# A change to a kernel

A Trainium2 kernel in raw Bass. Each change is traced through the code before it is run; then its result is given, and at the end why.

## The inputs

From the reference program:

~~~python
D_MODEL = 1024
BATCH = 1
SEQ = 256
DEPTH = 2
CHUNK = 64
HEAD_DIM = 64
A_HEADS = 8
A_WIDTH = A_HEADS * HEAD_DIM
A_LEFT_CHUNKS = 8
A_BAND = (A_LEFT_CHUNKS + 1) * CHUNK
REL_CLIP = 256
POOL_WINDOWS = (2, 4, 8, 16)
POOL_GROUPS = 4
POOL_GROUP_DIM = 128
B_WIDTH = POOL_GROUPS * POOL_GROUP_DIM
C_HEADS = 4
C_QK_WIDTH = C_HEADS * 2 * HEAD_DIM
C_V_DIM = 2 * HEAD_DIM
C_WIDTH = C_HEADS * C_V_DIM
Q_BLOCK = 128
ROPE_THETA = 500000.0
ROPE_DIM = HEAD_DIM // 4
N_BRANCH = 3
IN_SIZES = [A_WIDTH] * 3 + [B_WIDTH] + [C_QK_WIDTH] * 2 + [C_WIDTH] + [D_MODEL] * N_BRANCH
D_IN = sum(IN_SIZES)
N_EXPERTS = 64
TOP_K = 8
N_GROUPS = 8
TOPK_GROUPS = 4
EXPERT_DIM = 256
ROUTED_SCALE = 2.5
DISPATCH_BLOCK = 128
DN_ALPHA = (2 * DEPTH) ** 0.25
DN_BETA = (8 * DEPTH) ** -0.25
LN_EPS = 1e-5
RMS_EPS = 1e-5
kernel_name = "hybrid_chunk_causal_moe_trunk"
_drawn_inputs = setup_inputs
def setup_inputs(seed: int = 0) -> dict:
    key = jax.random.key(seed)
    ks = jax.random.split(key, 24)
    L, D, E, F = DEPTH, D_MODEL, N_EXPERTS, EXPERT_DIM
    def nrm(k, shape, scale):
        return jax.random.normal(k, shape, jnp.float32) * scale
    return {
        "x": nrm(ks[0], (BATCH, SEQ, D), 1.0),
        "w_in": nrm(ks[1], (L, D, D_IN), D ** -0.5),
        "rel_bias": nrm(ks[2], (L, A_HEADS, 2 * REL_CLIP + 1), 0.2),
        "pool_w": nrm(ks[3], (L, POOL_GROUPS, POOL_GROUP_DIM, POOL_GROUP_DIM), POOL_GROUP_DIM ** -0.5),
        "pool_scale": 1.0 + nrm(ks[4], (L, B_WIDTH), 0.05),
        "lambda_q1": nrm(ks[5], (L, HEAD_DIM), 0.1),
        "lambda_k1": nrm(ks[6], (L, HEAD_DIM), 0.1),
        "lambda_q2": nrm(ks[7], (L, HEAD_DIM), 0.1),
        "lambda_k2": nrm(ks[8], (L, HEAD_DIM), 0.1),
        "subln_g": 1.0 + nrm(ks[9], (L, C_V_DIM), 0.05),
        "w_branch_a": nrm(ks[10], (L, A_WIDTH, D), A_WIDTH ** -0.5),
        "w_branch_b": nrm(ks[11], (L, B_WIDTH, D), B_WIDTH ** -0.5),
        "w_branch_c": nrm(ks[12], (L, C_WIDTH, D), C_WIDTH ** -0.5),
        "w_out": nrm(ks[13], (L, D, D), D ** -0.5 * DN_BETA),
        "ln1_g": 1.0 + nrm(ks[14], (L, D), 0.05),
        "ln1_b": nrm(ks[15], (L, D), 0.02),
        "router_w": nrm(ks[16], (L, D, E), D ** -0.5),
        "router_bias": nrm(ks[17], (L, E), 0.01),
        "expert_w_gate_up": nrm(ks[18], (L, E, D, 2 * F), D ** -0.5),
        "expert_w_down": nrm(ks[19], (L, E, F, D), F ** -0.5 * DN_BETA),
        "shared_w_gate_up": nrm(ks[20], (L, D, 2 * F), D ** -0.5),
        "shared_w_down": nrm(ks[21], (L, F, D), F ** -0.5 * DN_BETA),
        "ln2_g": 1.0 + nrm(ks[22], (L, D), 0.05),
        "ln2_b": nrm(ks[23], (L, D), 0.02),
    }
def setup_inputs(seed=0):
    import zlib
    import numpy as np
    out = dict(_drawn_inputs(seed))
    spreads = {}
    factors = {}
    for name, (base, spread) in spreads.items():
        noise = np.random.default_rng([zlib.crc32(name.encode()), seed]).standard_normal(out[name].shape)
        drawn = base * np.exp(spread * noise) if base else spread * noise
        out[name] = __import__('jax').numpy.asarray(drawn.astype(out[name].dtype))
    for name, factor in factors.items():
        out[name] = (out[name] * factor).astype(out[name].dtype)
    return out
~~~

## The kernel

This version passes the check below. Parts that the changes do not touch are left out, as marked.

~~~python
from contextlib import ExitStack
import concourse.bass as bass
from concourse import mybir
F32 = mybir.dt.float32
F32R = mybir.dt.float32r
BF16 = mybir.dt.bfloat16
I32 = mybir.dt.int32
ALU = mybir.AluOpType
ACT = mybir.ActivationFunctionType
AX = mybir.AxisListType.X
P = 128
D = 1024
KD = D // P
S = 256
TT = S // P
L = 2
CHUNK = 64
WIDTH = 512
KW = WIDTH // P
NE = 64
PAIRS = NE // 2
FE = 256
KF = FE // P
SLOTS = 64
USED = 56
ROUNDS = -(-S // USED)
GROUPS = 8
TOPK_GROUPS = 4
ROUTED_SCALE = 2.5
ALPHA = (2 * L) ** 0.25
LN_EPS = 1e-5
RMS_EPS = 1e-5
REL_CLIP = 256
NEG = -1e30
POOL_WINDOWS = (2, 4, 8, 16)
ROPE_THETA = 500000.0
ROPE_DIM = 16
CONST = {}
CONST_COLS = 0
# ... lines 40 to 43 left out
Z_BLOCKS = [("va", 1024), ("qa", 0), ("ka", 512), ("qc", 2048), ("kc", 2560), ("vc", 3072), ("ub", 1536),
            ("ga", 3584), ("ga", 4096), ("gb", 4608), ("gb", 5120), ("gc", 5632), ("gc", 6144)]
BLOCKS = ([("z", b) for b in range(9)] + [("branch", 0)] + [("z", 9), ("z", 10), ("branch", 1)]
          + [("z", 11), ("z", 12), ("branch", 2), ("out", 0), ("out", 1), ("shared_up", 0), ("shared_down", 0)])
NB = len(BLOCKS)
WBUFS = 3
UNITS = 8
def unit(i):
    return i // 4, (i % 4) // 2, i % 2
# ... lines 53 to 55 left out
    after = {
        5: sc(0), 6: sc(1), 7: tr(0) + sc(2), 8: [("pv", 0, 0)] + tr(1) + sc(3),
        9: [("pv", 1, 0)] + tr(2) + [("rope", 0, 0), ("rope", 0, 1)],
        10: [("pv", 2, 0)] + tr(3) + [("rope", 1, 0), ("rope", 1, 1)],
        11: [("pv", 3, 0)] + sc(4), 12: sc(5), 13: tr(4) + sc(6),
        14: [("pv", 4, 0)] + tr(5) + sc(7), 15: [("pv", 5, 0)] + tr(6), 16: [("pv", 6, 0)] + tr(7),
# ... lines 62 to 70 left out
PLAN = plan()
NT = len(PLAN)
INDEX = {task: n for n, task in enumerate(PLAN)}
RING = 4
CHUNKS = []
# ... lines 76 to 78 left out
NC = len(CHUNKS)
CHUNK_AT = {c: n for n, c in enumerate(CHUNKS)}
LAST_TASK = [("z", 2 * b + h, 0) if kind == "z" else ("branch", b, 2 * h + 1) for kind, b, h in CHUNKS]
AFTER_TASK = {task: n + WBUFS for n, task in enumerate(LAST_TASK) if n + WBUFS < NC}
def low_tasks():
    at = {}
    for task, n in AFTER_TASK.items():
        first = INDEX[task]
        last = first
        while last + 1 < NT and PLAN[last + 1][0] not in ("z", "branch"):
            last += 1
        inside = [PLAN[k] for k in range(first, last + 1) if PLAN[k][0] == "scores" and PLAN[k][2] == 1]
        long = [PLAN[k] for k in range(first, last + 1) if PLAN[k] == ("rms", 0, 0)]
        at[inside[0] if inside else long[0] if long else PLAN[last]] = n
    return at
LOW_AT = low_tasks()
assert len(LOW_AT) == len(AFTER_TASK)
BLOCK_OF_Z = {b: n for n, (kind, b) in enumerate(BLOCKS) if kind == "z"}
BLOCK_OF = {(kind, b): n for n, (kind, b) in enumerate(BLOCKS) if kind != "z"}
def build(nc, x, w_in, rel_bias, pool_w, pool_scale, lambda_q1, lambda_k1, lambda_q2, lambda_k2, subln_g,
# ... lines 99 to 101 left out
    with ExitStack() as ctx:
        def sb(name, shape, dt=F32):
            return ctx.enter_context(nc.sbuf_tensor(name, shape, dt))
        def sem(name):
            return ctx.enter_context(nc.semaphore(name))
# ... lines 107 to 111 left out
        pool_s_sb = sb("pool_s_sb", [P, L, KW])
        subln_sb = sb("subln_sb", [P, L])
        router_sb = sb("router_sb", [P, KD, NE])
        rbias_sb = sb("rbias_sb", [P, L, NE])
        before_b = sb("before_b", [P, P], BF16)
        ones_b = sb("ones_b", [P, P], BF16)
        gate_s = sb("gate_s", [P, 1])
        eps = sb("eps", [P, 2])
        nlam = sb("nlam", [P, L])
        lam_sum = sb("lam_sum", [P, L, 2])
        neg_max = sb("neg_max", [P, 2, 4])
        sums = sb("sums", [P, 2, 4])
        recips = sb("recips", [P, 2, 4])
# ... lines 125 to 133 left out
        over = sb("over", [P, ROUNDS - 1])
        count_i = sb("count_i", [P, L], I32)
        slot_of = sb("slot_of", [P, TT, ROUNDS * NE + 4])
        gate_f = sb("gate_f", [P, TT, NE])
        gate_parts = sb("gate_parts", [P, TT, NE, 2], F32R)
        picks = sb("picks", [P, TT, 2, 6], F32R)
        token_s = sb("token_s", [P, 1])
        onehot = sb("onehot", [P, 2, TT, 2 * P], F32R)
        xe_odd = sb("xe_odd", [P, KD, 4 * USED])
        onehot_t = sb("onehot_t", [P, S], F32R)
        hid = sb("hid", [P, FE])
        hid_t = sb("hid_t", [P, KF, P])
        def region(name, size):
            first = (nc.sbuf_base + 31) // 32 * 32
            sb(name, [P, size // 4])
            return lambda n, offset, shape, dt=F32: nc.alloc_sbuf_tensor_at(n, shape, dt, offset=first + offset)
        KB = 1024
        place = region("weights_region", 48 * KB)
        gu_a = place("gu_a", 0, [P, 2, KD, 2 * FE])
        dn_a = place("dn_a", 32 * KB, [P, 2, KF, D])
        w_hi = [place(f"w_hi{n}", 16 * n * KB, [P, KD, S], F32R) for n in range(WBUFS)]
# ... lines 155 to 210 left out
        banks = [ctx.enter_context(nc.psum_tensor(f"bank{n}", [P, 512], F32)) for n in range(8)]
        acc = [[banks[2 * t + h] for h in range(2)] for t in range(TT)]
        bank_shared = acc[0]
        bank_gather, bank_even, bank_odd, bank_t = banks[4:8]
        def const(name):
            a, b = CONST[name]
            return cst[:, a:b]
# ... lines 218 to 259 left out
        gates_ready = sem("gates_ready")
# ... lines 261 to 272 left out
        slots_turned = sem("slots_turned")
        gate_s_ready = sem("gate_s_ready")
        onehot_t_ready = sem("onehot_t_ready")
# ... lines 276 to 278 left out
        combined = sem("combined")
# ... lines 280 to 282 left out
        def at(l, task):
            n = l * NT + INDEX[task]
            return n, n % RING, n // RING
        def bank(l, task):
            return banks[4 + at(l, task)[1]]
        def wait_task(eng, l, task):
            eng.wait_ge(bank_ready, at(l, task)[0] + 1)
        def wait_evac(eng, l, task):
            _, b, uses = at(l, task)
            eng.wait_ge(bank_free[b], uses + 1)
        def free(ins, l, task):
            ins.then_inc(bank_free[at(l, task)[1]], 1)
        def more_rounds(eng, l):
            eng.wait_ge(count_ready, l + 1)
            more = eng.value_load(count_i[0:1, l:l + 1], min_val=0, max_val=ROUNDS - 1)
            return eng.snap(more).with_bounds(min_val=0, max_val=ROUNDS - 1)
        def x_tile(t, j):
            return t[:, 4 * (j % 2):4 * (j % 2) + 4, P * (j // 2):P * (j // 2) + P]
        def chunk_in(n):
            kind, b, h = CHUNKS[n]
            if kind == "z":
                return ring_w[:, BLOCK_OF_Z[b] % 2, :].rearrange("p (k n) -> p k n", k=KD)[:, :, S * h:S * h + S]
            return ring_w[:, BLOCK_OF[kind, b] % 2, :].rearrange("p (k n) -> p k n", k=KW)[:, :, WIDTH * h:WIDTH * h + WIDTH]
        def chunk_part(buffers, n):
            part = buffers[n % WBUFS][:]
            return part if CHUNKS[n][0] == "z" else part.rearrange("p (k a) n -> p k (a n)", k=KW)
        HALVES = PAIRS // 2
        TWELVE, LONG = 12, 2
        SHORT_FROM = 2 + TWELVE * LONG
        IN_LONG = SHORT_FROM // 3 + 1
        assert SHORT_FROM % 3 == 2 and SHORT_FROM % 2 == 0 and SHORT_FROM < PAIRS
        def short_steps(more):
            return more * HALVES + (HALVES - SHORT_FROM // 2)
        def short_loops(more):
            return more * (HALVES // 2) + (HALVES - SHORT_FROM // 2 - 1) // 2
        def loads_before(l, shorts, slot):
            return l * (IN_LONG - 1) if slot == 2 else l * IN_LONG + shorts
        def norm_std(act, l, which, t):
            act.wait_ge(var_ready, TT * (2 * l + which) + t + 1)
            nc.scalar.activation(std[:, t:t + 1], mean_var[:, t, 1:2], ACT.Sqrt,
                                 bias=eps[:, 0:1]).then_inc(std_ready, 1)
        def load_ln(eng, l, which):
            g, b = ((ln1_g, ln1_b), (ln2_g, ln2_b))[which]
            eng.dma_start(ln_gb[:, 0, :], g[l].partition_broadcast(P)).then_inc(ln_in, 16)
            eng.dma_start(ln_gb[:, 1, :], b[l].partition_broadcast(P)).then_inc(ln_in, 16)
        def load_bias(eng, l):
            head = 2 * REL_CLIP + 1
            rows = bass.AP(tensor=rel_bias.tensor, offset=rel_bias.offset + l * 8 * head + REL_CLIP - P + 1,
                           ap=[[1, P], [head, 8], [1, S]])
            eng.dma_start(bias_rev, rows).then_inc(bias_in, 16)
        def load_params(eng, l):
            eng.dma_start(router_sb[:], router_w[l].rearrange("(p k) e -> p k e", k=KD)).then_inc(params_in, 16)
            eng.dma_start(pool_w_sb[:], pool_w[l].rearrange("g c d -> c g d")).then_inc(params_in, 16)
        block = ctx.enter_context(nc.Block())
        @block.sync
        def _(sp):
# ... lines 339 to 375 left out
            def load_up(l, slot, pair, experts=(0, 2)):
                if slot == 2 and experts == (0, 2):
                    for e in range(2):
                        load_up(l, slot, pair, (e, e + 1))
                    return
                a, b = experts
                sp.dma_start(gu[slot][:, a:b], expert_w_gate_up[l, bass.ds(2 * pair + a, b - a)]
                             .rearrange("e (p k) n -> p e k n", k=KD)).then_inc(gu_in[slot], 16)
            def load_down(l, slot, pair):
                sp.dma_start(dn[slot], expert_w_down[l, bass.ds(2 * pair, 2)]
                             .rearrange("e (p k) n -> p e k n", k=KF)).then_inc(dn_in[slot], 16)
            def load_after(l, slot, pair, used):
                sp.wait_ge(up_done, used)
                sp.sem_inc(loads_cleared, 1)
                load_up(l, slot, pair)
                sp.wait_ge(y_done, 2 * used)
                sp.sem_inc(loads_cleared, 1)
                load_down(l, slot, pair)
            def load_consts():
                sp.dma_start(cst[:, P:], consts[:, P:CONST["before"][0]]).then_inc(const_in, 16)
                sp.dma_start(before_in, consts[:, CONST["before"][0]:]).then_inc(const_in, 16)
            def load_smalls():
                for l in range(L):
                    for n, vec in enumerate((lambda_q1, lambda_k1, lambda_q2, lambda_k2)):
                        sp.dma_start(lam_in[:, l, n, :], vec[l].partition_broadcast(P)).then_inc(small_in, 16)
                    sp.dma_start(rbias_sb[:, l, :], router_bias[l].partition_broadcast(P)).then_inc(small_in, 16)
                    with nc.allow_non_contiguous_dma(reason="a few hundred words, once"):
                        sp.dma_start(pool_s_sb[:, l], pool_scale[l].rearrange("(g p) -> p g", p=P)).then_inc(small_in, 16)
                        sp.dma_start(subln_sb[:, l:l + 1], subln_g[l].rearrange("(p a) -> p a", a=1)).then_inc(small_in, 16)
            start = 0
            for l in range(L):
# ... lines 407 to 439 left out
                if l + 1 < L:
                    sp.wait_ge(up_done, 2 * start + SHORT_FROM - 2)
                    for n in range(2):
                        load_block(l + 1, n)
# ... lines 444 to 453 left out
        def _(pool):
            for l in range(L):
                pool.wait_ge(bias_in, 16 * (l + 1))
                pool.memset(bias_rev[0:CHUNK, :, 0:CHUNK], NEG).then_inc(bias_masked, 1)
                for task in PLAN:
# ... lines 459 to 463 left out
                    W = P * (qt + 1)
# ... lines 465 to 470 left out
                    else:
                        ins.then_inc(scaled, 1)
                        pool.wait_ge(scaled, l * 4 + i - 3)
                        pool.tensor_tensor(p[:, 0::2, :], p[:, 0::2, :], p[:, 1::2, :], ALU.add).then_inc(probs_ready, 1)
        @block.scalar
        def _(act):
            def split_high(l, n):
                kind, b, h = CHUNKS[n]
                block = BLOCK_OF_Z[b] if kind == "z" else BLOCK_OF[kind, b]
                if (l, n) == (0, 0):
                    act.wait_ge(first_in, 16)
                elif h == 0 or (l, n) == (0, 1):
                    act.wait_ge(block_in[block % 2], 16 * (l * (NB // 2) + block // 2 + 1))
                nc.scalar.copy(chunk_part(w_hi, n), chunk_in(n)).then_inc(w_hi_ready, 1)
            def x_high(l, j):
                task = ("xt", 0, j)
                wait_task(act, l, task)
                nc.scalar.copy(x_tile(x_hi, j),
                               bank(l, task)[:].rearrange("p (c n) -> p c n", c=4)).then_inc(x_hi_ready, 1)
            start = 0
            for l in range(L):
# ... lines 492 to 575 left out
                if l + 1 < L:
                    load_params(act, l + 1)
                def gather_out(m, q, half):
                    act.wait_ge(gathered, 4 * m + q + 1)
                    nc.scalar.copy(xe_t[half][:, 2 * q:2 * q + 2, :],
                                   bank_gather[:, 0:8 * USED].rearrange("p (c n) -> p c n", c=2)).then_inc(xe_ready, 1)
                def pair_step(n, odd, following=None, half=0, last=False):
                    bank_up, bank_other = (bank_even, bank_odd)[::-1 if odd else 1]
                    if last and odd and l + 1 < L:
                        split_high(l + 1, 2)
                    act.wait_ge(up_done, n + 1)
                    nc.scalar.activation(hid[:], bank_up[:, 0:FE], ACT.Silu).then_inc(silu_ready, 1)
                    if last and not odd and l + 1 < L:
                        split_high(l + 1, 0)
                        split_high(l + 1, 1)
                    if following is not None:
                        for q in (2 * odd, 2 * odd + 1):
                            gather_out(following, q, half)
                    for h in range(2):
                        act.wait_ge(y_done, 2 * n + h + 1)
                        nc.scalar.copy(y_hi[:, 512 * h:512 * h + 512], (bank_other, bank_up)[h][:]).then_inc(y_hi_ready, 1)
                for q in range(4):
                    gather_out(start, q, 0)
# ... lines 599 to 619 left out
        def _(dve):
            steps = [0]
            def step(ins):
                ins.then_inc(dve_step, 1)
                steps[0] += 1
            def settle():
                dve.wait_ge(dve_step, steps[0])
            v = nc.vector
            def setup():
                dve.wait_ge(x_in[0], 32)
                dve.wait_ge(const_in, 32)
                v.tensor_copy(before_b[:], before_in).then_inc(setup_done, 1)
                v.tensor_copy(ones_b[:], const("ones")).then_inc(setup_done, 1)
                v.tensor_copy(picks[:, :, :, 4:6], const("token").unsqueeze(2).unsqueeze(3).to_broadcast([P, TT, 2, 2])
                              ).then_inc(setup_done, 1)
                v.memset(eps[:, 0:1], LN_EPS).then_inc(setup_done, 1)
                v.memset(slot_of[:, :, ROUNDS * NE:], -float(S)).then_inc(setup_done, 1)
                v.memset(eps[:, 1:2], RMS_EPS).then_inc(setup_done, 1)
                dve.wait_ge(setup_done, 6)
            def first_low():
                dve.wait_ge(w_hi_ready, 1)
                lo, full, hi = chunk_part(w_lo, 0), chunk_in(0), chunk_part(w_hi, 0)
                for c in range(2):
                    ks = slice(KW * c, KW * c + KW)
                    v.tensor_tensor(lo[:, ks, :], full[:, ks, :], hi[:, ks, :].bitcast(F32),
                                    ALU.subtract).then_inc((first_low_ready, w_lo_ready)[c], 1)
            def split_low(l, n):
                dve.wait_ge(w_hi_ready, NC * l + n + 1)
                v.tensor_tensor(chunk_part(w_lo, n), chunk_in(n), chunk_part(w_hi, n).bitcast(F32),
                                ALU.subtract).then_inc(w_lo_ready, 1)
            def lambda_sums():
                dve.wait_ge(small_in, 16 * 7 * L)
                for l in range(L):
                    step(v.tensor_tensor(lam_in[:, l, 0::2, :], lam_in[:, l, 0::2, :], lam_in[:, l, 1::2, :], ALU.mult))
                    step(v.tensor_scalar(subln_sb[:, l:l + 1], subln_sb[:, l:l + 1], 1.0 - lambda_init[l], None, ALU.mult))
                settle()
                for l in range(L):
                    ins = v.tensor_reduce(lam_sum[:, l, :], lam_in[:, l, 0::2, :], AX, ALU.add)
                    if l < L - 1:
                        step(ins)
                ins.then_inc(lam_ready, 1)
            def lambdas():
                dve.wait_ge(lam_exp, 1)
                step(v.tensor_tensor(nlam[:], lam_sum[:, :, 1], lam_sum[:, :, 0], ALU.subtract))
                settle()
                for l in range(L):
                    step(v.tensor_scalar(nlam[:, l:l + 1], nlam[:, l:l + 1], -lambda_init[l], None, ALU.add))
            def x_low(l, j):
                task = ("xt", 0, j)
                dve.wait_ge(x_hi_ready, 4 * l + j + 1)
                free(v.tensor_tensor(x_tile(x_lo, j), bank(l, task)[:].rearrange("p (c n) -> p c n", c=4),
                                     x_tile(x_hi, j).bitcast(F32), ALU.subtract), l, task)
# ... lines 672 to 686 left out
            def norm_apply(l, which, t):
                    k = 2 * l + which
                    row = x_tok[:, t, :]
                    dve.wait_ge(ln_in, 32 * (k + 1))
                    dve.wait_ge(var_ready, TT * k + t + 1)
                    step(v.scalar_tensor_tensor(out=row, in0=row, scalar=mean_var[:, t, 0:1], in1=ln_gb[:, 0, :],
                                                op0=ALU.subtract, op1=ALU.mult))
                    dve.wait_ge(std_ready, TT * k + t + 1)
                    step(v.reciprocal(rstd[:, t:t + 1], std[:, t:t + 1]))
                    settle()
                    v.scalar_tensor_tensor(out=row, in0=row, scalar=rstd[:, t:t + 1], in1=ln_gb[:, 1, :],
                                           op0=ALU.mult, op1=ALU.add).then_inc(ln_done, 1)
            def pool_windows(l):
                wait_evac(dve, l, ("z", 12, 0))
# ... lines 701 to 768 left out
            def ranks(l):
                task = ("rank", 0, 0)
                b = bank(l, task)
                wait_task(dve, l, task)
                step(v.tensor_tensor(slot_of[:, :, 0:NE], b[:, 0:TT * NE].rearrange("p (t e) -> p t e", t=TT), sel[:],
                                     ALU.mult))
                free(v.tensor_reduce(count_f[:], b[:, TT * NE:(TT + 1) * NE], AX, ALU.max), l, task)
                settle()
                step(v.tensor_tensor(slot_of[:, :, 0:NE], slot_of[:, :, 0:NE], choice[:], ALU.add))
                settle()
            def gating(l):
                step(v.tensor_tensor(score[:], score[:], sel[:], ALU.mult))
                settle()
                step(v.tensor_reduce(wsum[:], score[:], AX, ALU.add))
                settle()
                step(v.reciprocal(wsum[:], wsum[:]))
                settle()
                for t in range(TT):
                    step(v.tensor_scalar(gate_f[:, t, :], score[:, t, :], wsum[:, t:t + 1], ROUTED_SCALE,
                                         ALU.mult, ALU.mult))
                settle()
                step(v.tensor_copy(gate_parts[:, :, :, 0], gate_f[:]))
                settle()
                step(v.tensor_tensor(gate_parts[:, :, :, 1], gate_f[:], gate_parts[:, :, :, 0].bitcast(F32), ALU.subtract))
                settle()
            def later_rounds(l):
                wait_evac(dve, l, ("rank", 0, 0))
                step(v.tensor_tensor(over[:], count_f[:, 0:1].to_broadcast([P, ROUNDS - 1]), const("rounds"), ALU.is_gt))
                settle()
                step(v.tensor_reduce(count_f[:], over[:], AX, ALU.add))
                settle()
                v.tensor_scalar(count_i[:, l:l + 1], count_f[:], 0.0, None, ALU.add).then_inc(count_ready, 1)
                for r in range(1, ROUNDS):
                    step(v.tensor_scalar(slot_of[:, :, r * NE:(r + 1) * NE], slot_of[:, :, 0:NE], float(-USED * r), None,
                                         ALU.add))
                settle()
            def slots(col, half):
                iota = const("iota").unsqueeze(1).unsqueeze(1).to_broadcast([P, TT, 4, SLOTS])
                rank = slot_of[:, :, bass.ds(col, 4)].unsqueeze(3).to_broadcast([P, TT, 4, SLOTS])
                v.tensor_tensor(onehot[:, half].rearrange("p t (e c) -> p t e c", e=4), rank, iota,
                                ALU.is_equal).then_inc(s_ready, 1)
            def gates(col):
                for u in range(2):
                    v.tensor_copy(picks[:, :, u, 0:4].rearrange("p t (e a) -> p t e a", e=2),
                                  gate_parts[:, :, bass.ds(col + 2 * u, 2), :]).then_inc(gates_ready, 1)
            start = 0
            for l in range(L):
                for task in PLAN:
# ... lines 817 to 836 left out
                    elif kind == "scores":
                        branch, qt, g = unit(i)
                        W = P * (qt + 1)
# ... lines 840 to 853 left out
                        if j == 1:
                            wait_evac(dve, l, ("scores", i, 0))
                            wait_evac(dve, l, task)
                            v.tensor_reduce(neg_max[:, i % 2, :], probs[i % 2][:, :, 0:W], AX, ALU.max,
                                            negate=True).then_inc(max_ready, 1)
                            if task in LOW_AT:
                                split_low(l, LOW_AT[task])
# ... lines 861 to 883 left out
                    elif kind == "rope":
# ... lines 885 to 894 left out
                        wait_evac(dve, l, task)
                        v.tensor_tensor(raw, plain, turned, ALU.add).then_inc(rope_ready, 1)
                    elif kind == "pool":
                        wait_task(dve, l, task)
# ... lines 899 to 950 left out
                        dve.wait_ge(shared_up_done, 2 * (l + 1))
                        dve.wait_ge(sh_silu_ready, l + 1)
                        v.tensor_tensor(sh_t, sh_silu, bank_shared[1][:].rearrange("p (c n) -> p c n", c=2),
                                        ALU.mult).then_inc(sh_ready, 1)
                    if task == ("rank", 0, 0):
                        ranks(l)
                        slots(0, 0)
                        gating(l)
                        gates(0)
                        later_rounds(l)
                        slots(4, 1)
                def pair_step(n, odd, combined_before, following=None, half=0):
                    bank_up, bank_other = (bank_even, bank_odd)[::-1 if odd else 1]
                    dve.wait_ge(slots_turned, n + 1)
                    for e in range(2):
                        rows = slice(SLOTS * e, SLOTS * e + SLOTS)
                        v.tensor_reduce(gate_s[rows, :], bank_t[rows, 2 * e:2 * e + 2], AX, ALU.add).then_inc(gate_s_ready, 1)
                    v.tensor_copy(token_s[:], bank_t[:, 4:5]).then_inc(gate_s_ready, 1)
                    if following is not None:
                        slots(4 * (following + 1), half)
                        gates(4 * (following & (HALVES - 1)))
                    dve.wait_ge(gate_s_ready, 3 * n + 3)
                    dve.wait_ge(silu_ready, n + 1)
                    v.scalar_tensor_tensor(out=hid[:], in0=hid[:], scalar=gate_s[:, 0:1], in1=bank_up[:, FE:2 * FE],
                                           op0=ALU.mult, op1=ALU.mult).then_inc(hid_ready, 1)
                    dve.wait_ge(hid_turned, n + 1)
                    v.tensor_copy(hid_t[:], bank_up[:, 0:FE].rearrange("p (k n) -> p k n", k=KF)).then_inc(hid_t_ready, 1)
                    if combined_before is not None:
                        dve.wait_ge(combined, combined_before)
                    v.tensor_scalar(onehot_t[:], const("tokens"), token_s[:, 0:1], None, ALU.is_equal).then_inc(onehot_t_ready, 1)
                    for h in range(2):
                        dve.wait_ge(y_hi_ready, 2 * n + h + 1)
                        part = slice(512 * h, 512 * h + 512)
                        v.tensor_tensor(y_lo[:, part], (bank_other, bank_up)[h][:], y_hi[:, part].bitcast(F32),
                                        ALU.subtract).then_inc(y_ready, 1)
                for n in range(2):
                    pair_step(2 * start + n, n, 2 * start - l + 1 if n else None, 1 if n else None, 0)
                with dve.Fori(0, LONG) as i:
                    for u in range(TWELVE):
                        n = 2 * start + TWELVE * i + 2 + u
                        pair_step(n, u % 2, n - l, TWELVE // 2 * i + 2 + u // 2 if u % 2 else None, (1 + u // 2) % 2)
                more = more_rounds(dve, l)
                with dve.Fori(0, short_loops(more)) as i:
                    for u in range(4):
                        n = 2 * start + 4 * i + SHORT_FROM + u
                        pair_step(n, u % 2, n - l, 2 * i + SHORT_FROM // 2 + 1 + u // 2 if u % 2 else None, (1 + u // 2) % 2)
                start = start + more * HALVES + HALVES
                for u in range(2):
                    n = 2 * start - 2 + u
                    pair_step(n, u, n - l)
                    if u == 0 and l + 1 < L:
                        for c in range(WBUFS):
                            split_low(l + 1, c)
                norm_stats(l, 1, 0)
                norm_apply(l, 1, 0)
                norm_stats(l, 1, 1)
# ... lines 1007 to 1011 left out
        def _(pe):
            mm = nc.tensor.matmul
            def acquire(l, task):
                n, b, uses = at(l, task)
                if uses:
                    pe.wait_ge(bank_free[b], uses)
            def block_ready(l, n):
                pe.wait_ge(block_in[n % 2], 16 * (l * (NB // 2) + n // 2 + 1))
            def slot_of_block(n, k):
                return ring_w[:, n % 2, :].rearrange("p (k n) -> p k n", k=k)
            def route_tile(l, t):
                for g in (2 * t, 2 * t + 1):
                    wait_evac(pe, l, ("xt", 1, g))
                for k in range(KD):
                    ins = mm(bank(l, ("router", 0, 0))[:, NE * t:NE * t + NE], x_t[:, k, P * t:P * t + P],
                             router_sb[:, k, :], start=(k == 0), stop=(k == KD - 1))
                return ins
            def shared_up(half, t):
                weights = slot_of_block(BLOCK_OF["shared_up", 0], KD)
                tokens = slice(P * t, P * t + P)
                for c in range(2):
                    col = FE * half + P * c
                    for k in range(KD):
                        ins = mm(bank_shared[half][:, S * c + P * t:S * c + P * t + P], weights[:, k, col:col + P],
                                 x_t[:, k, tokens], start=(k == 0), stop=(k == KD - 1))
                return ins
# ... lines 1038 to 1057 left out
            for l in range(L):
                for task in PLAN:
# ... lines 1060 to 1101 left out
                    elif kind == "scores":
                        branch, qt, g = unit(i)
                        W = P * (qt + 1)
# ... lines 1105 to 1121 left out
                    elif kind == "pv":
# ... lines 1123 to 1125 left out
                        if i in (0, 4):
                            first = 0 if branch == 0 else 10
                            wait_evac(pe, l, ("z", first, 0))
                            wait_evac(pe, l, ("z", first + 1, 0))
                        for m in range(4 if branch == 0 else 2):
                            for kt in range(qt + 1):
# ... lines 1132 to 1174 left out
                    elif kind == "rank":
# ... lines 1176 to 1178 left out
                        mm(b[:, 0:NE], before_b[:], sel_b[:, 0, :], start=True, stop=True)
                        mm(b[:, NE:2 * NE], ones_b[:], sel_b[:, 0, :], start=True, stop=False)
                        mm(b[:, NE:2 * NE], before_b[:], sel_b[:, 1, :], start=False, stop=True)
                        mm(b[:, 2 * NE:3 * NE], ones_b[:], sel_b[:, 0, :], start=True, stop=False)
                        ins = mm(b[:, 2 * NE:3 * NE], ones_b[:], sel_b[:, 1, :], start=False, stop=True)
                    ins.then_inc(bank_ready, 1)
                    if l and task in (("xt", 0, 1), ("xt", 0, 3)):
# ... lines 1186 to 1192 left out
                        shared_up(0, 0)
                    elif task == ("xt", 1, 3):
                        shared_up(1, 0)
                    elif kind == "router":
                        for half in range(2):
                            shared_up(half, 1).then_inc(shared_up_done, 1)
                def gather(m, q, half):
                    if q == 0:
                        pe.wait_ge(s_ready, m + 1 + l)
                    if q:
                        pe.wait_ge(xe_ready, 4 * m + q)
                    for c in range(2):
                        k = 2 * q + c
                        for t in range(TT):
                            for part in (xg_hi, xg_lo):
                                picked = onehot[:, half, t, :].rearrange("p (e s) -> p e s", e=4)[:, :, 0:USED]
                                ins = mm(bank_gather[:, 4 * USED * c:4 * USED * c + 4 * USED], part[:, t, k, :], picked,
                                         start=(t == 0 and part is xg_hi), stop=(t == TT - 1 and part is xg_lo))
                    ins.then_inc(gathered, 1)
                def down_shared(t, h):
                    n = BLOCK_OF["shared_down", 0]
                    for k in range(KF):
                        ins = mm(acc[t][h][:], sh_t[:, k, P * t:P * t + P],
                                 ring_w[:, n % 2, D * k + 512 * h:D * k + 512 * h + 512],
                                 start=(k == 0), stop=(k == KF - 1))
                    return ins
                def combine(half, last=False):
                    for t in range(TT):
                        for part in (y_hi, y_lo):
                            ins = mm(acc[t][half][:], onehot_t[:, P * t:P * t + P], part[:, 512 * half:512 * half + 512],
                                     start=False, stop=True, skip_group_check=True)
                        if last:
                            ins.then_inc(acc_done, 1)
                    return ins
                def pair_step(n, m, half, first, odd, slot, loads, last=False):
                    bank_up, bank_other = (bank_even, bank_odd)[::-1 if odd else 1]
                    cols = slice(P * odd, P * odd + P)
                    pe.wait_ge(gates_ready, 2 * m + 2)
                    if not first:
                        pe.wait_ge(onehot_t_ready, n)
                    for t in range(TT):
                        ins = mm(bank_t[:, 0:6], onehot[:, half, t, cols], picks[:, t, odd, :], start=(t == 0), stop=(t == TT - 1))
                    ins.then_inc(slots_turned, 1)
                    pe.wait_ge(gu_in[slot], (32 if slot == 2 else 16) * loads)
                    if not first:
                        pe.wait_ge(y_ready, 2 * n - 1)
                    for k in range(KD):
                        if not odd and k % 2 == 0:
                            pe.wait_ge(xe_ready, 4 * m + k // 2 + 1)
                        for e in range(2):
                            c = USED * (2 * odd + e)
                            ins = mm(bank_up[SLOTS * e:SLOTS * e + USED, :], xe_t[half][:, k, c:c + USED],
                                     gu[slot][:, e, k, :], start=(k == 0), stop=(k == KD - 1))
                    ins.then_inc(up_done, 1)
                    if not last:
                        gather(m + 1, 2 * odd, 1 - half)
                    if not first:
                        pe.wait_ge(y_ready, 2 * n)
                        combine(0)
                    pe.wait_ge(hid_ready, n + 1)
                    for k in range(KF):
                        ins = nc.tensor.transpose(bank_up[:, P * k:P * k + P], hid[:, k::KF], ident)
                    ins.then_inc(hid_turned, 1)
                    if not last:
                        gather(m + 1, 2 * odd + 1, 1 - half)
                    if not first:
                        combine(1).then_inc(combined, 1)
                    pe.wait_ge(hid_t_ready, n + 1)
                    pe.wait_ge(dn_in[slot], 16 * loads)
                    for h in range(2):
                        for k in range(KF):
                            for e in range(2):
                                ins = mm((bank_other, bank_up)[h][SLOTS * e:SLOTS * e + SLOTS, :],
                                         hid_t[:, k, SLOTS * e:SLOTS * e + SLOTS],
                                         dn[slot][:, e, k, 512 * h:512 * h + 512], start=(k == 0), stop=(k == KF - 1))
                        ins.then_inc(y_done, 1)
                by_bank = {at(l, task)[1]: task for task in PLAN}
                pe.wait_ge(xg_hi_ready, TT * (l + 1))
                pe.wait_ge(xg_lo_ready, TT * (l + 1))
                wait_evac(pe, l, by_bank[0])
                block_ready(l, BLOCK_OF["shared_down", 0])
                for q in range(4):
                    gather(start, q, 0)
                    if q == 0:
                        pe.wait_ge(sh_ready, l + 1)
                    ins = down_shared(q // 2, q % 2)
                ins.then_inc(shared_down, 1)
                for b in range(1, RING):
                    wait_evac(pe, l, by_bank[b])
                for n in range(2):
                    pair_step(2 * start + n, start, 0, n == 0, n, n, loads_before(l, shorts, n) + 1)
                with pe.Fori(0, LONG) as i:
                    for u in range(TWELVE):
                        slot = (2 + u) % 3
                        pair_step(2 * start + TWELVE * i + 2 + u, start + TWELVE // 2 * i + 1 + u // 2, (1 + u // 2) % 2, False,
                                  u % 2, slot, loads_before(l, shorts, slot) + TWELVE // 3 * i + (2 + u) // 3 + 1)
                more = more_rounds(pe, l)
                with pe.Fori(0, short_loops(more)) as i:
                    for u in range(4):
                        pair_step(2 * start + 4 * i + SHORT_FROM + u, 2 * i + start + SHORT_FROM // 2 + u // 2, (1 + u // 2) % 2,
                                  False, u % 2, u % 2, loads_before(l, shorts, u % 2) + 2 * i + u // 2 + IN_LONG + 1)
                shorts = shorts + short_steps(more)
                start = start + more * HALVES + HALVES
                for u in range(2):
                    pair_step(2 * start - 2 + u, start - 1, 1, False, u, u, loads_before(l + 1, shorts, u), last=True)
                pe.wait_ge(onehot_t_ready, 2 * start)
                pe.wait_ge(y_ready, 4 * start)
                combine(0, last=True)
                combine(1, last=True)
def _constants():
    import numpy as np
    c = np.zeros((P, CONST_COLS), np.float32)
    def put(name, value):
        a, b = CONST[name]
        c[:, a:b] = value
    p = np.arange(P)
    half = ROPE_DIM // 2
# ... lines 1310 to 1337 left out
_INS = ["x", "w_in", "rel_bias", "pool_w", "pool_scale", "lambda_q1", "lambda_k1", "lambda_q2", "lambda_k2",
        "subln_g", "w_branch_a", "w_branch_b", "w_branch_c", "w_out", "ln1_g", "ln1_b", "router_w", "router_bias",
        "expert_w_gate_up", "expert_w_down", "shared_w_gate_up", "shared_w_down", "ln2_g", "ln2_b"]
def kernel(**inputs):
# ... lines 1342 to 1347 left out
    for name in _INS:
        a = _np.ascontiguousarray(inputs[name])
        arrays[f"in_{name}"] = a
        args.append(nc.dram_tensor(f"in_{name}", a.shape, _mybir.dt.from_np(a.dtype), kind="ExternalInput").ap())
    table = _constants()
    arrays["in_consts"] = table
    args.append(nc.dram_tensor("in_consts", table.shape, _mybir.dt.from_np(table.dtype), kind="ExternalInput").ap())
    args.append([0.8 - 0.6 * float(_np.exp(-0.3 * l)) for l in range(L)])
    args.append(nc.dram_tensor("out_0", (1, S, D), _mybir.dt.float32, kind="ExternalOutput").ap())
# ... lines 1357 to 1360 left out
~~~

## The check

Each version is built for the chip and then run in the instruction-level simulator with its race detector on. The run must end, and the outputs must be finite and agree with the reference within bounds. A version can fail by a data race, a semaphore race, a deadlock, NaN or inf, wrong values, a read of memory that it has not written, or a refusal by the build. The simulator fills memory that was never written with NaN and refuses most reads of bytes that still belong to an earlier tile. The race detector takes semaphore waits and drains, with what follows from them, as order. Queue order serves between TensorE's matmuls and transposes, except in the row-tile case below; on another engine it does not order a compute instruction's write after an earlier compute instruction's read, whatever the distance. It also counts as data races, when nothing orders them, two engines on one PSUM bank and 32-partition quadrant, reads included; two matmuls from different row tiles of one tiling mode into one bank and quadrant; and two Pool instructions in which different Q7 cores both read or both write the same 16 partitions, the cores being counted from each operand's start partition. A wait on an engine's compute instruction covers its earlier compute instructions. Most reads of SBUF or PSUM bytes last written under another tensor's name are refused, padding included.

## Change 1, to the kernel above

~~~diff
--- before.py
+++ after.py
@@ -115,7 +115,7 @@
         rbias_sb = sb("rbias_sb", [P, L, NE])
         before_b = sb("before_b", [P, P], BF16)
         ones_b = sb("ones_b", [P, P], BF16)
-        gate_s = sb("gate_s", [P, 1])
+        gate_s = sb("gate_s", [P, 2])
         eps = sb("eps", [P, 2])
         nlam = sb("nlam", [P, L])
         lam_sum = sb("lam_sum", [P, L, 2])
@@ -137,8 +137,8 @@
         gate_f = sb("gate_f", [P, TT, NE])
         gate_parts = sb("gate_parts", [P, TT, NE, 2], F32R)
         picks = sb("picks", [P, TT, 2, 6], F32R)
-        token_s = sb("token_s", [P, 1])
-        onehot = sb("onehot", [P, 2, TT, 2 * P], F32R)
+        token_s = sb("token_s", [P, 2])
+        onehot = sb("onehot", [P, TT, 2 * P], F32R)
         xe_odd = sb("xe_odd", [P, KD, 4 * USED])
         onehot_t = sb("onehot_t", [P, S], F32R)
         hid = sb("hid", [P, FE])
@@ -802,10 +802,10 @@
                     step(v.tensor_scalar(slot_of[:, :, r * NE:(r + 1) * NE], slot_of[:, :, 0:NE], float(-USED * r), None,
                                          ALU.add))
                 settle()
-            def slots(col, half):
+            def slots(col):
                 iota = const("iota").unsqueeze(1).unsqueeze(1).to_broadcast([P, TT, 4, SLOTS])
                 rank = slot_of[:, :, bass.ds(col, 4)].unsqueeze(3).to_broadcast([P, TT, 4, SLOTS])
-                v.tensor_tensor(onehot[:, half].rearrange("p t (e c) -> p t e c", e=4), rank, iota,
+                v.tensor_tensor(onehot[:].rearrange("p t (e c) -> p t e c", e=4), rank, iota,
                                 ALU.is_equal).then_inc(s_ready, 1)
             def gates(col):
                 for u in range(2):
@@ -954,50 +954,57 @@
                                         ALU.mult).then_inc(sh_ready, 1)
                     if task == ("rank", 0, 0):
                         ranks(l)
-                        slots(0, 0)
+                        slots(0)
                         gating(l)
                         gates(0)
                         later_rounds(l)
-                        slots(4, 1)
-                def pair_step(n, odd, combined_before, following=None, half=0):
-                    bank_up, bank_other = (bank_even, bank_odd)[::-1 if odd else 1]
-                    dve.wait_ge(slots_turned, n + 1)
+                def picked(m, group, behind=True):
+                    dve.wait_ge(slots_turned, m + 1)
+                    if behind:
+                        dve.wait_ge(onehot_t_ready, 2 * m)
+                    got = bank_t[:, 0:12].rearrange("p (u n) -> p u n", u=2)
                     for e in range(2):
                         rows = slice(SLOTS * e, SLOTS * e + SLOTS)
-                        v.tensor_reduce(gate_s[rows, :], bank_t[rows, 2 * e:2 * e + 2], AX, ALU.add).then_inc(gate_s_ready, 1)
-                    v.tensor_copy(token_s[:], bank_t[:, 4:5]).then_inc(gate_s_ready, 1)
-                    if following is not None:
-                        slots(4 * (following + 1), half)
-                        gates(4 * (following & (HALVES - 1)))
-                    dve.wait_ge(gate_s_ready, 3 * n + 3)
+                        v.tensor_reduce(gate_s[rows, :], got[rows, :, 2 * e:2 * e + 2], AX, ALU.add).then_inc(gate_s_ready, 1)
+                    v.tensor_copy(token_s[:], got[:, :, 4]).then_inc(gate_s_ready, 1)
+                    slots(4 * (group + 1))
+                    gates(4 * ((group + 1) & (HALVES - 1)))
+                def pair_step(n, m, odd, combined_before, following=None):
+                    bank_up, bank_other = (bank_even, bank_odd)[::-1 if odd else 1]
+                    dve.wait_ge(gate_s_ready, 3 * m + 3)
                     dve.wait_ge(silu_ready, n + 1)
-                    v.scalar_tensor_tensor(out=hid[:], in0=hid[:], scalar=gate_s[:, 0:1], in1=bank_up[:, FE:2 * FE],
+                    v.scalar_tensor_tensor(out=hid[:], in0=hid[:], scalar=gate_s[:, odd:odd + 1], in1=bank_up[:, FE:2 * FE],
                                            op0=ALU.mult, op1=ALU.mult).then_inc(hid_ready, 1)
                     dve.wait_ge(hid_turned, n + 1)
                     v.tensor_copy(hid_t[:], bank_up[:, 0:FE].rearrange("p (k n) -> p k n", k=KF)).then_inc(hid_t_ready, 1)
                     if combined_before is not None:
                         dve.wait_ge(combined, combined_before)
-                    v.tensor_scalar(onehot_t[:], const("tokens"), token_s[:, 0:1], None, ALU.is_equal).then_inc(onehot_t_ready, 1)
+                    v.tensor_scalar(onehot_t[:], const("tokens"), token_s[:, odd:odd + 1], None, ALU.is_equal).then_inc(onehot_t_ready, 1)
                     for h in range(2):
                         dve.wait_ge(y_hi_ready, 2 * n + h + 1)
                         part = slice(512 * h, 512 * h + 512)
                         v.tensor_tensor(y_lo[:, part], (bank_other, bank_up)[h][:], y_hi[:, part].bitcast(F32),
                                         ALU.subtract).then_inc(y_ready, 1)
+                    if following is not None:
+                        picked(m + 1, following)
+                picked(start, 0, behind=l > 0)
                 for n in range(2):
-                    pair_step(2 * start + n, n, 2 * start - l + 1 if n else None, 1 if n else None, 0)
+                    pair_step(2 * start + n, start, n, 2 * start - l + 1 if n else None, 1 if n else None)
                 with dve.Fori(0, LONG) as i:
                     for u in range(TWELVE):
                         n = 2 * start + TWELVE * i + 2 + u
-                        pair_step(n, u % 2, n - l, TWELVE // 2 * i + 2 + u // 2 if u % 2 else None, (1 + u // 2) % 2)
+                        following = TWELVE // 2 * i + 2 + u // 2
+                        pair_step(n, start + following - 1, u % 2, n - l, following if u % 2 else None)
                 more = more_rounds(dve, l)
                 with dve.Fori(0, short_loops(more)) as i:
                     for u in range(4):
                         n = 2 * start + 4 * i + SHORT_FROM + u
-                        pair_step(n, u % 2, n - l, 2 * i + SHORT_FROM // 2 + 1 + u // 2 if u % 2 else None, (1 + u // 2) % 2)
+                        following = 2 * i + SHORT_FROM // 2 + 1 + u // 2
+                        pair_step(n, start + following - 1, u % 2, n - l, following if u % 2 else None)
                 start = start + more * HALVES + HALVES
                 for u in range(2):
                     n = 2 * start - 2 + u
-                    pair_step(n, u, n - l)
+                    pair_step(n, start - 1, u, n - l)
                     if u == 0 and l + 1 < L:
                         for c in range(WBUFS):
                             split_low(l + 1, c)
@@ -1196,7 +1203,7 @@
                     elif kind == "router":
                         for half in range(2):
                             shared_up(half, 1).then_inc(shared_up_done, 1)
-                def gather(m, q, half):
+                def gather(m, q):
                     if q == 0:
                         pe.wait_ge(s_ready, m + 1 + l)
                     if q:
@@ -1205,10 +1212,17 @@
                         k = 2 * q + c
                         for t in range(TT):
                             for part in (xg_hi, xg_lo):
-                                picked = onehot[:, half, t, :].rearrange("p (e s) -> p e s", e=4)[:, :, 0:USED]
+                                picked = onehot[:, t, :].rearrange("p (e s) -> p e s", e=4)[:, :, 0:USED]
                                 ins = mm(bank_gather[:, 4 * USED * c:4 * USED * c + 4 * USED], part[:, t, k, :], picked,
                                          start=(t == 0 and part is xg_hi), stop=(t == TT - 1 and part is xg_lo))
                     ins.then_inc(gathered, 1)
+                    if q == 3:
+                        pe.wait_ge(gates_ready, 2 * (m + l) + 2)
+                        for u in range(2):
+                            for t in range(TT):
+                                ins = mm(bank_t[:, 6 * u:6 * u + 6], onehot[:, t, P * u:P * u + P], picks[:, t, u, :],
+                                         start=(t == 0), stop=(t == TT - 1))
+                        ins.then_inc(slots_turned, 1)
                 def down_shared(t, h):
                     n = BLOCK_OF["shared_down", 0]
                     for k in range(KF):
@@ -1226,13 +1240,6 @@
                     return ins
                 def pair_step(n, m, half, first, odd, slot, loads, last=False):
                     bank_up, bank_other = (bank_even, bank_odd)[::-1 if odd else 1]
-                    cols = slice(P * odd, P * odd + P)
-                    pe.wait_ge(gates_ready, 2 * m + 2)
-                    if not first:
-                        pe.wait_ge(onehot_t_ready, n)
-                    for t in range(TT):
-                        ins = mm(bank_t[:, 0:6], onehot[:, half, t, cols], picks[:, t, odd, :], start=(t == 0), stop=(t == TT - 1))
-                    ins.then_inc(slots_turned, 1)
                     pe.wait_ge(gu_in[slot], (32 if slot == 2 else 16) * loads)
                     if not first:
                         pe.wait_ge(y_ready, 2 * n - 1)
@@ -1245,16 +1252,17 @@
                                      gu[slot][:, e, k, :], start=(k == 0), stop=(k == KD - 1))
                     ins.then_inc(up_done, 1)
                     if not last:
-                        gather(m + 1, 2 * odd, 1 - half)
+                        gather(m + 1, 2 * odd)
                     if not first:
                         pe.wait_ge(y_ready, 2 * n)
+                        pe.wait_ge(onehot_t_ready, n)
                         combine(0)
                     pe.wait_ge(hid_ready, n + 1)
                     for k in range(KF):
                         ins = nc.tensor.transpose(bank_up[:, P * k:P * k + P], hid[:, k::KF], ident)
                     ins.then_inc(hid_turned, 1)
                     if not last:
-                        gather(m + 1, 2 * odd + 1, 1 - half)
+                        gather(m + 1, 2 * odd + 1)
                     if not first:
                         combine(1).then_inc(combined, 1)
                     pe.wait_ge(hid_t_ready, n + 1)
@@ -1272,7 +1280,7 @@
                 wait_evac(pe, l, by_bank[0])
                 block_ready(l, BLOCK_OF["shared_down", 0])
                 for q in range(4):
-                    gather(start, q, 0)
+                    gather(start, q)
                     if q == 0:
                         pe.wait_ge(sh_ready, l + 1)
                     ins = down_shared(q // 2, q % 2)
@@ -1281,7 +1289,7 @@
                     wait_evac(pe, l, by_bank[b])
                 for n in range(2):
                     pair_step(2 * start + n, start, 0, n == 0, n, n, loads_before(l, shorts, n) + 1)
-                with pe.Fori(0, LONG) as i:
+                for i in range(LONG):
                     for u in range(TWELVE):
                         slot = (2 + u) % 3
                         pair_step(2 * start + TWELVE * i + 2 + u, start + TWELVE // 2 * i + 1 + u // 2, (1 + u // 2) % 2, False,
~~~

### Trace

1. The hunks in order:
 - `gate_s`, `token_s`: `[P, 1]` to `[P, 2]`. `onehot`: two halves to one, 2 KiB per partition less.
 - `slots(col)`: no half index.
 - DVE: the `bank_t` readout moves out of `pair_step` into `picked(m, group, behind)`, once per group of four experts, with `slots` and `gates` after it. Scalars are indexed by `odd`. `picked` runs at the start of a layer and after each odd pair with a `following`.
 - PE `gather`: no half; at `q == 3` it waits on `gates_ready`, writes `bank_t[:, 0:12]` and increments `slots_turned`.
 - PE `pair_step`: the `bank_t` block goes, with its waits on `gates_ready` and `onehot_t_ready`; the latter returns before `combine(0)`.
 - PE long loop: `Fori` becomes a Python `range(LONG)`.

2. Constants. HALVES = 16, SHORT_FROM = 26, LONG = 2, TWELVE = 12. A layer has G = 16(more+1) groups. `short_loops(0)` is (16-13-1)//2 = 1.

3. Group numbers on DVE. Opening pairs: m = start, and n = 1 has following 1. Long loop, i = 0, u = 0,1: following 2, m = start+1, n = 2,3. i = 1, u = 10,11: following 13, m = start+12, n = 24,25. Short loop, i = 0: n = 26..29, m = start+13 and 14, following 14 and 15. Tail: n = 30,31, m = G-1 = 15. PE gives the same groups, with `start + 6*i + 1 + u // 2` and `2*i + start + 13 + u // 2`. Every m is n // 2.

4. `s_ready`. One layer has `slots(0)`, `slots(4)` from `picked(start, 0)`, and G-1 more: G+1. PE waits `m + 1 + l`; in layer 1 at m = start = G that is G+2, exactly its `slots(0)`. Agrees. The final column, 4G, lies in the four extra columns of `slot_of` at most.

5. `gates_ready`. A layer now has G+1 `gates` calls of two increments. PE waits `2 * (m + l) + 2`: m = 0 gives 2; m = 1 gives 4; layer 1's first gives 2G+4, which is its `gates(0)`. The surplus call has column `4 * (G & 15)` = 0, in range.

6. `slots_turned` and `gate_s_ready`. `gather(start, 3)` and `gather(m + 1, 3)` for m up to G-2 give G increments a layer, so `slots_turned >= m + 1` is exact. `picked` runs G times with three increments, so `3 * m + 3` covers both reductions and the `token_s` copy.

7. Is the single `onehot` overwritten while PE reads it? `slots` for group m+1 follows `slots_turned >= m + 1`, carried by the last `bank_t` matmul after all four gathers of m; matmuls complete in order, as the Trainium skill states for TensorE. PE's `gather(m + 1, 0)` then waits for the new `s_ready`. The race is closed in both directions.

8. Are `picks` and `bank_t` safe? `gates` for m+1 comes after the same `slots_turned`. PE's next write of `bank_t`, at `gather(m + 1, 3)`, waits for those `gates`, issued on DVE after all three reads of `bank_t`; that wait covers them, so no bank conflict with DVE there.

9. The opening gather now writes `bank_t`, which is banks[7], before `for b in range(1, RING): wait_evac(...)`. Can an old ring task still be read from it? The plan's text is left out. The wait in between is `gates_ready`, after `ranks(l)` on DVE, which reads the rank bank first. The rank result needs `sel_b`, which follows the router readout; `route_tile` makes PE wait for the evacuation of every `("xt", 1, g)`. If the closing four tasks are these kinds, as `by_bank` and the rank hook suggest, all four banks are evacuated by then. The placement is the least visible one but it has an order.

10. PSUM accumulation. For u = 0, t = 0 starts and t = 1 accumulates in columns 0:6; u = 1's start clears the whole bank's bits in these quadrants, as the Trainium skill's PSUM page says, but not data, and u = 0 is finished. Columns 6:12 then overwrite and accumulate. Values stay right.

11. Operands. `got[rows, :, 2*e:2*e+2]` is [64, 2, 2], reduced over X into [64, 2]; `got[:, :, 4]` is [128, 2] with step 6 into `token_s`. One PSUM input each, VectorE. For half e, gate columns 2e and 2e+1 are its high and low parts, as filled by `gates`. `odd` is a Python int in every call, so `gate_s[:, odd:odd+1]` is a legal scalar.

12. Rewriting `gate_s` and `token_s`. `picked(m)` waits `onehot_t_ready >= 2*m`; that is the count after pair 2m-1, whose `tensor_scalar` is the last reader of `token_s`, and the reader of `gate_s` is earlier on DVE. In layer 0 nothing was read before, so `behind=False` is harmless; layer 1 waits 2*start.

13. Can PE and DVE wait on each other? PE pair 2m waits at `gather(m + 1, 0)` for `picked(m)`, at the end of DVE pair 2m-1. That needs `y_hi_ready` from ACT, from `y_done` that PE raised in pair 2m-1, and `slots_turned` m+1, raised earlier in pair 2m-1. Its `gates(m)` came in `picked(m - 1)`. For the opening, `gates(0)` is issued in the task loop and `gather(start, 3)` needs only ACT's copies. `picked(15)` waits on `gather(15, 3)` inside PE pair 29, before its `y_done`. No cycle.

14. The dropped waits. `combine(0)` still has `onehot_t_ready >= n`; `y_ready >= 2n` also follows it on DVE. The rewrite of `onehot_t` keeps its wait on `combined`. `xe_t[half]` and `bank_gather` keep their `xe_ready` waits: 4m+4 is reached in the even pair before `gather(m + 1, 0)`.

15. The Python loop on PE. With i = 0, 1, `loads_before + 4*i + (2 + u) // 3 + 1` gives the former numbers: slot 2, u = 0: 1 then 5. `start` is a plain 0 in layer 0 and an expression in layer 1, as in the opening pairs. More instructions are emitted; nothing printed limits them.

16. Forecast: every recomputed count agrees and each shared buffer has a wait in both directions. The riskiest new access is the opening write of `bank_t` before the ring's evacuation waits; `pe.wait_ge(gates_ready, 2 * (m + l) + 2)` orders it after the rank evacuation and what preceded it. The residue is in the unseen plan and the expression handling in the unrolled loop. A pass is expected.

Verdict before the run: it passes the check (chance of passing: 83 in 100).

### Result

The version passed the check. It also gave the right result on a Trainium2 chip.

## Why change 1 passed

A near version failed with a data race:

~~~text
RaceCondition: Single-core race (core 0)
WRITE(token_s) without proper synchronization with prior op READ(token_s) which is DVE instruction #243, but this WRITE is only synchronized with DVE instructions through #242.
Prior Instruction I-2618 : DVE TensorScalarPtr wait:S[combined]>=1 out=[dt.float32r@onehot_t_set:[[256, 128], [1, 256]]] in=[dt.float32@cst_set+1350:[[1606, 128], [1, 256]], dt.float32@token_s_set+1:[[2, 128], [1, 1]]] op0=AluOpType.is_equal reverse0=False op1=AluOpType.bypass reverse1=False apply_transpose=False is_tensor_scalar_addr=False is_scalar_tensor_tensor=False is_tensor_tensor_scan=False negate_second_output=False  update:S[onehot_t_ready]++1
[cut]
~~~

From that version to this one:

~~~diff
--- before.py
+++ after.py
@@ -959,6 +959,8 @@
                         gates(0)
                         later_rounds(l)
-                def picked(m, group):
+                def picked(m, group, behind=True):
                     dve.wait_ge(slots_turned, m + 1)
+                    if behind:
+                        dve.wait_ge(onehot_t_ready, 2 * m)
                     got = bank_t[:, 0:12].rearrange("p (u n) -> p u n", u=2)
                     for e in range(2):
@@ -986,5 +988,5 @@
                     if following is not None:
                         picked(m + 1, following)
-                picked(start, 0)
+                picked(start, 0, behind=l > 0)
                 for n in range(2):
                     pair_step(2 * start + n, start, n, 2 * start - l + 1 if n else None, 1 if n else None)
~~~

The tightest place is the rewrite of `token_s` by `v.tensor_copy(token_s[:], got[:, :, 4])` in `picked`. It follows on the same engine the `tensor_scalar` that reads `token_s[:, odd:odd+1]` into `onehot_t`. By the check's stated rule, queue order on VectorE does not order a write after an earlier read.

The message names the read: `token_s_set+1`, waiting `combined` >= 1. That is pair n = 1 of layer 0. The text of the writing instruction is cut, but it is likely the copy in `picked(1, 1)`. The waits before it stop one instruction short, "through #242" against #243. Likely #242 is the copy into `hid_t`: PE waits for `hid_t_ready`, raises `y_done`, and ACT's `y_hi_ready` follows from that. PE's only `onehot_t_ready` wait before that point, just before `combine(0)` in pair 1, asks for 1, which is pair 0's increment.

`dve.wait_ge(onehot_t_ready, 2 * m)` asks for 2 at m = 1, exactly the increment of the read in question. `gate_s` is read before the `hid_t` copy, so the same wait covers it too. `behind=l > 0` skips the wait only in layer 0's opening, where `start` is 0 and nothing has been read; in layer 1 the opening waits for `2 * start`.

The trace in hindsight. The forecast was right. Step 12 decided it: it finds that `onehot_t_ready >= 2*m` is the count after pair 2m-1, the last reader of `token_s`, and that is the line whose absence raised the race. Step 16 instead ranks the opening write of `bank_t` as riskiest. That order rested in step 9 on the left-out plan ("If the closing four tasks are these kinds"). Step 15's plain 0 for `start` on PE also lies in left-out lines. The pass settles both doubts for this run, including the ring bank and the unrolled PE loop.

To carry over. When a per-partition scalar buffer is refilled once per group instead of once per pair, check that a wait or an explicit drain before the refill covers its last reader, even on the same VectorE queue. Check that the count reaches that very reader and not the instruction before it.
